# A change to a kernel

A Trainium2 kernel in Tile. Each change is traced through the code before it is run; then its result is given, and at the end why.

## The inputs

From the reference program:

~~~python
D_MODEL = 1024
BATCH = 1
SEQ = 512
DEPTH = 2
GRID_W = 64
CTX_LEN = 256
HEAD_DIM = 64
NA_HEADS = 8
NA_WIDTH = NA_HEADS * HEAD_DIM
WIN_R = 8
WIN_C = 16
GQA_Q_HEADS = 8
GQA_KV_HEADS = 2
GQA_GROUP = GQA_Q_HEADS // GQA_KV_HEADS
GQA_WIDTH = GQA_Q_HEADS * HEAD_DIM
GQA_KV_WIDTH = GQA_KV_HEADS * HEAD_DIM
Q_BLOCK = 128
ROPE_THETA = 10000.0
ROT_AXIS = HEAD_DIM // 2
EPS = 1e-6
SPLIT_SIZES = (NA_WIDTH, NA_WIDTH, GQA_KV_WIDTH, GQA_KV_WIDTH,
               NA_WIDTH, GQA_WIDTH, NA_WIDTH, GQA_WIDTH, D_MODEL, D_MODEL)
KV_COLS = 2 * NA_WIDTH + 2 * GQA_KV_WIDTH
IN_COLS = sum(SPLIT_SIZES)
kernel_name = "hybrid_na_gqa_prefix_dit"
_drawn_inputs = setup_inputs
def setup_inputs(seed: int = 0) -> dict:
    key = jax.random.key(seed)
    ks = jax.random.split(key, 16)
    f32 = jnp.float32
    nrm = lambda k, shape, s: jax.random.normal(k, shape, f32) * s
    return {
        "x": nrm(ks[0], (BATCH, SEQ, D_MODEL), 1.0),
        "c": nrm(ks[1], (BATCH, D_MODEL), 1.0),
        "ctx": nrm(ks[2], (BATCH, CTX_LEN, D_MODEL), 1.0),
        "c_ctx": nrm(ks[3], (D_MODEL,), 1.0),
        "w_ada": nrm(ks[4], (DEPTH, D_MODEL, 3 * D_MODEL), D_MODEL ** -0.5),
        "b_ada": nrm(ks[5], (DEPTH, 3 * D_MODEL), 0.02),
        "norm_g": 1.0 + nrm(ks[6], (DEPTH, D_MODEL), 0.05),
        "w_in": nrm(ks[7], (DEPTH, D_MODEL, IN_COLS), D_MODEL ** -0.5),
        "q_norm_a": 1.0 + nrm(ks[8], (DEPTH, HEAD_DIM), 0.05),
        "k_norm_a": 1.0 + nrm(ks[9], (DEPTH, HEAD_DIM), 0.05),
        "q_norm_b": 1.0 + nrm(ks[10], (DEPTH, HEAD_DIM), 0.05),
        "k_norm_b": 1.0 + nrm(ks[11], (DEPTH, HEAD_DIM), 0.05),
        "rpb": nrm(ks[12], (DEPTH, NA_HEADS, 2 * WIN_R - 1, 2 * WIN_C - 1), 0.1),
        "w_o_a": nrm(ks[13], (DEPTH, NA_WIDTH, D_MODEL), NA_WIDTH ** -0.5),
        "w_o_b": nrm(ks[14], (DEPTH, GQA_WIDTH, D_MODEL), GQA_WIDTH ** -0.5),
        "w_out": nrm(ks[15], (DEPTH, D_MODEL, D_MODEL), D_MODEL ** -0.5),
    }
def setup_inputs(seed=0):
    import zlib
    import numpy as np
    out = dict(_drawn_inputs(seed))
    spreads = {}
    factors = {'b_ada': 3.645,
     'norm_g': 3.98,
     'q_norm_a': 8.0,
     'k_norm_a': 8.0,
     'q_norm_b': 8.0,
     'k_norm_b': 8.0,
     'rpb': 8.0}
    for name, (base, spread) in spreads.items():
        noise = np.random.default_rng([zlib.crc32(name.encode()), seed]).standard_normal(out[name].shape)
        drawn = base * np.exp(spread * noise) if base else spread * noise
        out[name] = __import__('jax').numpy.asarray(drawn.astype(out[name].dtype))
    for name, factor in factors.items():
        out[name] = (out[name] * factor).astype(out[name].dtype)
    return out
~~~

## The kernel

This version passes the check below. Parts that the changes do not touch are left out, as marked.

~~~python
from contextlib import ExitStack
import concourse.bass as bass
import concourse.tile as tile
from concourse import mybir
from concourse._compat import with_exitstack
F32 = mybir.dt.float32
F32R = mybir.dt.float32r
BF16 = mybir.dt.bfloat16
AF = mybir.ActivationFunctionType
ALU = mybir.AluOpType
AX = mybir.AxisListType.X
DM = 1024
# ... lines 13 to 15 left out
HD = 64
GRID_W = 64
ROWS = 8
KT = DM // 128
EPS = 1e-6
NEG = -1.0e30
NP_NA = (7, 8)
STAGE_T = (1, 2)
NP_GQ = (10, 11)
NT_NA, NT_GQ = 2, 2
NA_POOL = (1, 3)
GQ_POOL = (1, 3)
# ... lines 28 to 36 stand in the diff
def R(ap):
    return ap.bitcast(F32R)
def F(ap):
    return ap.bitcast(F32)
@with_exitstack
def hybrid_kernel(es: ExitStack, tc, x, ctx, cvec, w_ada, w_ada0, small, gvec, w_in, w_o_a, w_o_b, w_out,
                  bias_int, bias_edge, rope, ident_d, out):
    nc = tc.nc
    V, S, G, T = nc.vector, nc.scalar, nc.gpsimd, nc.tensor
    cp = es.enter_context(tc.tile_pool(name="cp", bufs=1))
    bigp = es.enter_context(tc.tile_pool(name="bigp", bufs=9))
    wp = es.enter_context(tc.tile_pool(name="wp", bufs=8))
    sp = es.enter_context(tc.tile_pool(name="sp", bufs=3))
    ztp = es.enter_context(tc.tile_pool(name="ztp", bufs=2))
    drp = es.enter_context(tc.tile_pool(name="drp", bufs=1, space=bass.MemoryType.DRAM))
    uid = [0]
    def nm(s):
        uid[0] += 1
        return f"{s}_{uid[0]}"
    def big(name):
        return bigp.tile([128, 3072], F32, tag="big", name=nm(name))
    pm = {}
    def ps_pool(stack, kind, bufs, cols):
        pool = tc.tile_pool(name=nm("ps" + kind), bufs=bufs, space=bass.MemoryType.PSUM, reuse_waits="tile")
        pm[kind] = (stack.enter_context(pool), cols)
# ... lines 62 to 64 left out
    def open_ps(x=0, **kinds):
# ... lines 66 to 71 left out
        for kind, (bufs, cols) in kinds.items():
            ps_pool(pm["es"], kind, bufs, cols)
    def psw(n=512, kind="w"):
        if kind == "w":
            kind = "f" if pm["i"] % pm["n"] == 0 else "x"
            pm["i"] += 1
        pool, cols = pm[kind]
        return pool.tile([128, cols], F32, tag=kind, name=nm("ps" + kind))[:, :n]
    x0, ctx0 = x[0], ctx[0]
    o_lat = out[0].rearrange("(r c) d -> c r d", c=GRID_W)
    xs1 = drp.tile([NLAT, DM], F32, name="xs1")
    zs = drp.tile([128, 4, NTOK], F32, name="zs")
    gd = [drp.tile([16, 128], F32, name=f"gd{i}") for i in range(2)]
    cd = drp.tile([16, 128], F32, name="cd")
    gs = [drp.tile([128, 4, NTOK], F32, name=f"gs{c}") for c in range(4)]
    def x_src(t):
        if t < 4:
            return x0[128 * t:128 * t + 128, :]
        return ctx0[(t - 4) * 128:(t - 3) * 128, :]
    es_n = ExitStack()
    open_ps(x=5)
    ident = cp.tile([128, 128], F32, name="ident")
    st_es = ExitStack()
    stp = st_es.enter_context(tc.tile_pool(name="stp", bufs=1))
    crow = stp.tile([16, 128], F32, name="crow")
# ... lines 97 to 137 stand in the diff
        row = lambda a: a.unsqueeze(1).to_broadcast([128, 2, n])
# ... lines 139 to 174 stand in the diff
            cb[h] = pool.tile([128, 2, 512], F32, tag="cb", name=nm("cb"), bufs=1)
            for v in range(nv):
                src = cd[8 * v + 4 * h:8 * v + 4 * h + 4].rearrange("k p -> (k p)").unsqueeze(0)
                nc.sync.dma_start(cb[h][:, v, :], src.to_broadcast([128, 512]))
        def load_tile(h, i):
            cb["w"] = pool.tile([128, 512], F32, tag="rawb", name=nm("rawb"), bufs=2)
            nc.sync.dma_start(cb["w"], w_ada[l, h, i])
        def dot(h, i, v):
            if v == 0:
                load_tile(h, i)
            w = cb["w"]
            o = w if v == nv - 1 else pool.tile([128, 512], BF16, tag="junk", name=nm("junk"), bufs=1)
            behind(ON_DVE, lambda: V.tensor_tensor_reduce(o, w, cb[h][:, v, :], 1.0, 0.0, ALU.mult, ALU.add,
                                                          asum[:, i, h, v:v + 1]))
        res = []
        for h in halves:
            res += [lambda h=h: load(h)] + [lambda h=h, i=i, v=v: dot(h, i, v) for i in tiles for v in range(nv)]
        return res
    def ada_sum(a, b, nv):
        s = sp.tile([128, b - a, 2], F32, tag="as", name=nm("as"), bufs=1)
        V.tensor_tensor(s[:, :, 0:nv], asum[:, a:b, 0, 0:nv], asum[:, a:b, 1, 0:nv], ALU.add)
        return s
    def ada_mod(l):
        mod_finish(l, ada_sum(0, 16, 2).rearrange("p (a k) v -> p a k v", a=2), 0, 8)
    def ada_gate(l, nv):
        g = sp.tile([128, 2, 8], F32, tag="ag", name=nm("ag"), bufs=1)
        n = 8 * nv
        V.tensor_tensor(g[:, 0:nv], ada_sum(16, 24, nv)[:, :, 0:nv].rearrange("p k v -> p v k"),
                        gcol[:, 52 + 8 * l:60 + 8 * l].unsqueeze(1).to_broadcast([128, nv, 8]), ALU.add)
        V.tensor_scalar(g[:, 0:nv], g[:, 0:nv], 0.5, None, ALU.mult)
        nc.sync.dma_start(gd[l][0:n].rearrange("n p -> p n"), g[:, 0:nv].rearrange("p v k -> p (v k)"))
    def rstd(ss, n, eps_n, w):
        a = sp.tile([128, 8], F32, tag="rsa", name=nm("rsa"))
        G.tensor_scalar(a[:, :w], ss, eps_n, None, ALU.add)
        b = sp.tile([128, 8], F32, tag="rsb", name=nm("rsb"))
        G.tensor_tensor(b[:, :w], a[:, :w], ehalf[:, :w], ALU.pow)
        return b[:, :w]
    def make_hx(l, t, xt, hx, pool):
        full = pool.tile([128, 8, 128], F32, tag="full", name=nm("full"), bufs=2)
        ss = sp.tile([128, 1], F32, tag="ss1", name=nm("ss1"))
        S.activation(full.rearrange("p a b -> p (a b)"), xt, AF.Square, accum_out=ss)
        rs = rstd(ss, 1, DM * EPS, 1)
        y = pool.tile([128, DM], F32, tag="y", name=nm("y"), bufs=1)
        V.tensor_scalar(y, xt, rs, None, ALU.mult)
        v = 0 if t < 4 else 1
        full = pool.tile([128, 8, 128], F32, tag="full", name=nm("full"), bufs=2)
        for h in range(2):
            pt = psw(512, "t")
            for k in range(4):
                T.transpose(pt[:, 128 * k:128 * k + 128], y[:, 512 * h + 128 * k:512 * h + 128 * k + 128], ident)
            for k in range(4):
                kk = 4 * h + k
                S.activation(full[:, kk, :], pt[:, 128 * k:128 * k + 128], AF.Identity,
                             bias=modc[:, l, v, kk:kk + 1], scale=modc[:, l, v, 8 + kk:9 + kk])
            hi = hx[0][h].rearrange("p (k n) -> p k n", k=4)[:, :, 128 * t:128 * t + 128]
# ... lines 230 to 258 stand in the diff
        for k in range(k0, k0 + nk):
            raw = raw_tile()
            nc.sync.dma_start(raw[:, :n], src[128 * k:128 * k + 128, col0:col0 + n])
            hi = pool.tile([128, 512], F32R, tag="whi" + x, name=nm("whi"), bufs=bufs)
            S.copy(hi[:, :n], raw[:, :n])
            lo = pool.tile([128, 512], F32R, tag="wlo" + x, name=nm("wlo"), bufs=bufs)
            e = lo_eng(k)
            e.tensor_tensor(lo[:, :n], raw[:, :n], F(hi[:, :n]), ALU.subtract)
            res.append((hi, lo))
        return res
    def load_w2(src, col0, nk, lo_eng):
        res = []
        for i in range(nk // 2):
            raw = raw_tile()
            nc.sync.dma_start(raw.rearrange("p (k n) -> p k n", k=2),
                              src[256 * i:256 * i + 256, col0:col0 + 256].rearrange("(k p) n -> p k n", k=2))
            hi = wp.tile([128, 512], F32R, tag="whi", name=nm("whi"), bufs=8)
            S.copy(hi, raw)
            lo = wp.tile([128, 512], F32R, tag="wlo", name=nm("wlo"), bufs=8)
            lo_eng(i).tensor_tensor(lo, raw, F(hi), ALU.subtract)
            res += [(hi[:, c:c + 256], lo[:, c:c + 256]) for c in (0, 256)]
        return res
    pool_lo = lambda k: G
    bq_lo = lambda k: G if k % 4 == 0 else V
    mix_lo = lambda k: V if k % 2 == 1 else G
    def hx_k(hx, part, k):
        return hx[part][k // 4].rearrange("p (k n) -> p k n", k=4)[:, k % 4, :]
    def mm3(ps, lhs, rhs, first, last):
        T.matmul(ps, lhs[0], rhs[0], start=first, stop=False)
        T.matmul(ps, lhs[0], rhs[1], start=False, stop=False)
        T.matmul(ps, lhs[1], rhs[0], start=False, stop=last)
    def tok_mm(ps, w, n, a, t, k0, k1):
        for k in range(k0, k1):
            hi, lo = a(0, k), a(1, k)
            mm3(ps, (R(hi[:, 128 * t:128 * t + 128]), R(lo[:, 128 * t:128 * t + 128])),
                (w[k][0][:, :n], w[k][1][:, :n]), k == 0, k == KT - 1)
    def tok_proj(w, n, a, t, evac):
        ps = psw(n)
        tok_mm(ps, w, n, a, t, 0, KT)
        evac(t, ps)
        turn_late(hp["lag"])
    def chan_proj(w, f, a, n0, n1, evac):
        ps = psw(n1 - n0)
        nk = len(w)
        for k in range(nk):
            hi, lo = a(0, k), a(1, k)
# ... lines 305 to 324 stand in the diff
            behind(ON_PE, hp["late"].pop(0))
    def run(fill, n):
        for _ in range(min(n, len(fill))):
            fill.pop(0)()
    def head_rstd(ps, nh):
        sq = hp["p"].tile([128, 512], F32, tag="sq", name=nm("sq"), bufs=2)
        S.activation(sq[:, :64 * nh], ps, AF.Square)
        ss = sp.tile([128, 8], F32, tag="ss8", name=nm("ss8"))
        V.tensor_reduce(ss[:, :nh], sq[:, :64 * nh].rearrange("p (h d) -> p h d", d=64), AX, ALU.add)
        return rstd(ss[:, :nh], nh, HD * EPS, nh)
    def mul_heads(dst, ps, rs, nh):
        V.tensor_tensor(dst.rearrange("p (h d) -> p h d", d=64),
                        ps.rearrange("p (h d) -> p h d", d=64),
                        rs.unsqueeze(2).to_broadcast([128, nh, 64]), ALU.mult)
    def to_channels(*a):
        hp["late"].append(lambda: turn(*a))
    def turn(y, npair, dst, t, perm, g):
        n = 128 * npair
        pt = psw(n, "t")
        for j in range(npair):
            T.transpose(pt[:, 128 * j:128 * j + 128], y[:, 128 * j:128 * j + 128], ident)
        if perm and t in (0, 3):
            src = pt.rearrange("p (j s n) -> p j s n", j=npair, s=2)
# ... lines 348 to 352 left out
        else:
            c0 = 128 * t + (64 if perm and t < 4 else 0)
            src = pt.rearrange("p (j n) -> p j n", j=npair)
            d = dst[:, :, c0:c0 + 128]
        if g is None:
            S.copy(d, src)
        else:
            S.activation(d, src, AF.Copy, scale=g)
    def evac_na(dst, perm, g, bufs=2, copy=None):
        def f(t, ps):
            y = hp["p"].tile([128, 512], F32, tag="y", name=nm("y"), bufs=bufs)
            if copy is not None:
                copy(t)(y, ps)
                ps = y
            rs = head_rstd(ps, 8)
            mul_heads(y, ps, rs, 8)
            to_channels(y, 4, dst, t, perm, g)
        return f
    def split_v(ps, hi, lo, hi_src=None):
        S.copy(R(hi), ps)
        V.tensor_tensor(R(lo), ps, hi, ALU.subtract)
    def evac_va(dsts):
        def f(t, ps):
# ... lines 376 to 378 left out
            hi, lo = d[:, :, 0:4:3, :], d[:, :, 1:3, :]
            split_v(s, hi, lo)
        return f
    def rope_heads(npair, ps, rs, ta, tb, dst, t):
        nh, n = 2 * npair, 128 * npair
        y = hp["p"].tile([128, 512], F32, tag="ry", name=nm("ry"), bufs=2)
        mul_heads(y[:, :n], ps, rs, nh)
        r = hp["p"].tile([128, n], F32, tag=f"rr{npair}", name=nm("rr"), bufs=4 if npair == 1 else 3)
        yv = y[:, :n].rearrange("p (h d) -> p h d", d=64)
        rv = r[:, :n].rearrange("p (h d) -> p h d", d=64)
        V.tensor_tensor(rv, yv, ta.unsqueeze(1).to_broadcast([128, nh, 64]), ALU.mult)
        if tb is not None:
            G.tensor_tensor(yv, yv, tb.unsqueeze(1).to_broadcast([128, nh, 64]), ALU.mult)
            rg = r[:, :n].rearrange("p (g s j) -> p g s j", s=2, j=16)
# ... lines 393 to 399 stand in the diff
        a_hx = lambda part, k: hx_k(hx, part, k)
        spans = [(0, 512), (512, 768)] if first else [(0, 512)]
        W = w_in[l]
        nv = 2 if first else 1
        def gate_steps(halves, pool):
            return (ada_steps(l, range(16, 24), halves, nv, pool)
                    + ([lambda: ada_gate(l, nv)] if 1 in halves else []))
        gq = gcol[:, 48 + 2 * l:49 + 2 * l]
        gk = cp.tile([128, 1], F32, name=nm("gk"))
        V.tensor_scalar(gk, gcol[:, 49 + 2 * l:50 + 2 * l], 8.0, None, ALU.mult)
        att = {}
        def fill_chunks(col0, dst, spill, silu, eng):
            def evac(f, n0, n1, ps):
                if spill is None:
                    d = dst().rearrange("p (f n) -> p f n", f=4)[:, f, n0:n1]
                else:
                    d = ztp.tile([128, 512], F32, tag="zt", name=nm("zt"))[:, :n1 - n0]
                S.activation(d, ps, AF.Tanh, scale=0.5)
                if silu:
                    V.scalar_tensor_tensor(d, d, 1.0, ps, ALU.add, ALU.mult)
                if spill is not None:
                    nc.sync.dma_start(spill[:, f, n0:n1], d)
            res = []
            for i in range(2):
                st = {}
                def ld(i=i, st=st):
                    st["w"] = load_w2(W, col0 + 256 * i, KT, eng)
                res.append((ld, [lambda f=f, n0=n0, n1=n1, i=i, st=st:
                                 chan_proj(st["w"], f, a_hx, n0, n1, lambda f, a, b, ps: evac(2 * i + f, a, b, ps))
                                 for f in range(2) for n0, n1 in spans]))
            return res
        def in_order(chunks):
            res = [ld for ld, _ in chunks[:2]]
            for i, (_, pieces) in enumerate(chunks):
                res += pieces
                if i + 2 < len(chunks):
                    res.append(chunks[i + 2][0])
# ... lines 437 to 439 left out
        def g_chunks(c):
            col0 = (C_GA, C_GB, C_GA + 512, C_GB + 512)[c]
            return fill_chunks(col0, None, gs[c], False, mix_lo)
        gated = {}
        def hilo_tiles(name):
            return [big(name + part).rearrange("p (f n) -> p f n", f=4) for part in "hl"]
        def hilo(src, dst, fs):
            sv = src.rearrange("p (f n) -> p f n", f=4)
            for f in fs:
                S.copy(R(dst[0][:, f, :ntok]), sv[:, f, :ntok])
                G.tensor_tensor(R(dst[1][:, f, :ntok]), sv[:, f, :ntok], dst[0][:, f, :ntok], ALU.subtract)
        def load_tg(c):
            nc.sync.dma_start(tg[c].rearrange("p (f n) -> p f n", f=4)[:, :, :ntok], gs[c][:, :, :ntok])
        def o_chunks(br, prepare, evac):
            src = (w_o_a if br == "a" else w_o_b)[l]
            act = lambda part, k: gated[br][part][:, k, :]
            res = []
            for i in range(4):
                st = {}
                def ld(i=i, st=st):
                    st["w"] = load_w2(src, 256 * i, 4, mix_lo)
                pieces = [lambda f=f, n0=n0, n1=n1, i=i, st=st:
                          chan_proj(st["w"], f, act, n0, n1, lambda f, a, b, ps: evac(2 * i + f, a, b, ps))
                          for f in range(2) for n0, n1 in spans]
                res.append((ld, ([prepare] if i == 0 and prepare else []) + pieces))
            return res
        def prepare():
            gated["a"] = hilo_tiles("ga")
            hilo(za, gated["a"], range(4))
            for c in (0, 2):
                tg[c] = big("tg")
                load_tg(c)
        def tg_part(c, f, n0, n1):
            return tg[2 * (f // 4) + c].rearrange("p (f n) -> p f n", f=4)[:, f % 4, n0:n1]
        def evac_a(f, n0, n1, ps):
            a = tg_part(0, f, n0, n1)
            V.scalar_tensor_tensor(a, a, 1.0, ps, ALU.add, ALU.mult)
# ... lines 477 to 498 stand in the diff
            ev = evac_na(kav, False, gk, 5, lambda t: V.tensor_copy if t % 2 else S.copy)
            for t in range(5):
                ev(t, pss[t])
            hp["lag"] = 4
            bg = ada_steps(1, range(16), (0,), 2, hp["p"])
        else:
            hp["p"] = bgp_es.enter_context(tc.tile_pool(name=f"cp{l}", bufs=1, reuse_waits="tile"))
            w = load_w(W, C_AK, 512, KT, mix_lo)
            hp["lag"] = 2
            for t in range(6):
                tok_proj(w, 512, a_hx, t, evac_na(kav, False, gk, 4))
            bg = gate_steps((0, 1), hp["p"])
            run(bg, 1)
        per_bg = -(-len(bg) // (2 + qt))
        va = [big("va0"), big("va1")]
        w = load_w(W, C_AV, 512, KT, mix_lo)
        for t in range(6):
            tok_proj(w, 512, a_hx, t, evac_va(va))
            if first:
                if t == 0:
                    ev(5, pss[5])
# ... lines 520 to 522 left out
        qav = big("qa").rearrange("p (j n) -> p j n", j=4)
        w = load_w(W, C_AQ, 512, KT, mix_lo, own=hp["p"])
        za = big("za")
        fill = fill_chunks(C_AZ, lambda: za, None, True, mix_lo) + fill_chunks(C_BZ, None, zs, True, mix_lo)
# ... lines 527 to 531 left out
        for t in range(qt):
            tok_proj(w, 512, a_hx, t, evac_na(qav, True, gq, 5 if first else 4))
# ... lines 534 to 540 left out
        if True:
            def softmax_tail(p, n, r, pieces, eng=None):
                V.reciprocal(r, r)
                for i, (c0, c1) in enumerate(pieces):
                    if eng is None:
                        V.tensor_scalar(p[:, c0:c1], p[:, c0:c1], r[:, i:i + 1], 0.5, ALU.mult, ALU.mult)
                    else:
                        G.tensor_scalar(r[:, i:i + 1], r[:, i:i + 1], 0.5, None, ALU.mult)
                        G.tensor_tensor(p[:, c0:c1], p[:, c0:c1],
                                        r[:, i:i + 1].to_broadcast([128, c1 - c0]), ALU.mult)
            def transpose_split(blocks, n0=0, n1=512):
                pt = psw(512, "t")
                for src, c0 in blocks:
                    if c0 is None:
                        T.transpose(pt.rearrange("p (s n) -> p s n", n=64)[:, 0:8:7, :], src, ident)
                    else:
                        T.transpose(pt[:, c0:c0 + 128], src, ident)
                hi = att["p"].tile([128, 512], F32R, tag="pth", name=nm("pth"), bufs=att["nt"])
                lo = att["p"].tile([128, 512], F32R, tag="ptl", name=nm("ptl"), bufs=att["nt"])
                S.copy(hi[:, n0:n1], pt[:, n0:n1])
                V.tensor_tensor(lo[:, n0:n1], pt[:, n0:n1], F(hi[:, n0:n1]), ALU.subtract)
                return hi, lo
            def head_out(po, e, dst):
                n = dst.shape[-1]
                m, o = 64 * e, 64 * (1 - e)
                t1 = att["p"].tile([128, 512], F32, tag="ho", name=nm("ho"), bufs=1)
                S.copy(t1[m:m + 64, :n], po[o:o + 64, :n])
                V.tensor_tensor(t1[m:m + 64, :n], po[m:m + 64, :n], t1[m:m + 64, :n], ALU.add)
                G.tensor_tensor(dst, dst, t1[m:m + 64, :n], ALU.mult)
            def rows(a, half):
                return a[64 * half:64 * half + 64]
            def k_tile(e, zero):
                kh = att["p"].tile([128, 768], F32R, tag=f"kh{e}", name=nm("kh"), bufs=1)
                kl = att["p"].tile([128, 768], F32R, tag=f"kl{e}", name=nm("kl"), bufs=1)
                if zero:
                    V.tensor_scalar(rows(kl, 1 - e).rearrange("p (a b) -> p a b", b=128),
                                    rows(ident, 1 - e).unsqueeze(1).to_broadcast([64, 6, 128]),
                                    0.0, None, ALU.mult)
                return kh, kl
            def stage_k(src, e, kh, kl, dup):
                k = rows(src, e)
                V.tensor_copy(rows(kh, e), k)
                S.copy(rows(kh, 1 - e), k)
# ... lines 584 to 599 left out
            def ctx_scores(q, kh, kl):
                pss = ps_score()
# ... lines 602 to 613 left out
            def ctx_values(p, vsl, dst, e):
                hi, lo = transpose_split(
# ... lines 616 to 626 left out
            def open_att(name, width, n_p, n_t):
                st = ExitStack()
                att["p"] = st.enter_context(tc.tile_pool(name=name, bufs=2, reuse_waits="tile"))
# ... lines 630 to 644 left out
            def na_scores(h, q, kh, kl):
                load_bias(h)
                ps_ = []
                for i in range(4):
                    pss = ps_score()
# ... lines 650 to 666 left out
                    S.activation(p[:, :512], p[:, :512], AF.Exp, bias=mx[:, 0:1], scale=-1.0,
                                 accum_out=r[:, 0:1])
# ... lines 669 to 672 left out
            def na_values(h, ps_):
# ... lines 674 to 679 left out
                for k in range(2):
                    c0 = 256 + 128 * k
                    hi, lo = transpose_split(
# ... lines 683 to 686 left out
                hi, lo = transpose_split([(pe[:, 0:128], None), (p0[:, 0:128], 64), (p0[:, 128:256], 192),
# ... lines 688 to 691 left out
                hi, lo = transpose_split([(pe[:, 128:256], None), (p1[:, 128:256], 64), (p2[:, 0:128], 192),
# ... lines 693 to 751 left out
            gk = R(big("gk")).rearrange("p (a n) -> p a n", a=4)
            gkt = [(gk[:, 2 * e], gk[:, 2 * e + 1]) for e in range(2)]
            def evac_bkv(t, ps):
                rs = head_rstd(ps[:, 0:128], 2)
# ... lines 756 to 777 left out
            def evac_bq(t, ps):
                rs = head_rstd(ps, 8)
# ... lines 780 to 797 left out
            def gq_scores(q, kh, kl):
                ps_ = []
                for i in range(4):
                    pss = ps_score(768)
# ... lines 802 to 808 left out
                    softmax_tail(p, 768, r[:, 0:1], [(0, 768)], G if i in GQ_POOL else None)
                    ps_.append(p)
                    run(att["bg"], 1)
                return ps_
            def gq_values(h, ps_):
                e, kv = h % 2, h // 4
                def vsl(t):
                    return R(vb[:, t, kv, 64 * e:64 * e + 128])
                po = psw(512, "v")
                for k in range(6):
                    hi, lo = transpose_split([(pp[:, 128 * k:128 * k + 128], 128 * i)
                                              for i, pp in enumerate(ps_)])
                    T.matmul(po, vsl(k), hi, start=k == 0, stop=False)
                    T.matmul(po, vsl(k), lo, start=False, stop=k == 5)
# ... lines 823 to 825 left out
            def gq_first(h):
# ... lines 827 to 829 left out
                return ps_, ctx_scores(q, kh, kl) if first else None
            def early():
                for c in (1, 3):
                    tg[c] = big("tg")
# ... lines 834 to 836 left out
            bg = gate_steps((1,), att["p"]) if first else []
            pipeline(fill, 8, gq_first, values_of(zb, gq_values), early, bg)
            gq_es.close()
        with tc.tile_pool(name=f"mrg{l}", bufs=1, reuse_waits="tile") as mp:
            open_ps(x=5)
            extra = lambda name: mp.tile([128, 3072], F32, tag="extra", name=nm(name))
            gv = mp.tile([128, nv, DM], F32, tag="gate", name=nm("gate"), bufs=1)
            for v in range(nv):
                src = gd[l][8 * v:8 * v + 8].rearrange("k p -> (k p)").unsqueeze(0)
                nc.sync.dma_start(gv[:, v, :], src.to_broadcast([128, DM]))
            hilo(zb, gated["b"], [3])
            mg = []
            def evac_b(f, n0, n1, ps):
                a, b = tg_part(0, f, n0, n1), tg_part(1, f, n0, n1)
                V.scalar_tensor_tensor(b, b, 1.0, ps, ALU.add, ALU.mult)
                V.tensor_tensor(a, a, b, ALU.add)
                hi, lo = [m[:, f % 4, n0:n1] for m in mg[f // 4]]
                S.copy(R(hi), a)
                V.tensor_tensor(R(lo), a, hi, ALU.subtract)
            chunks = o_chunks("b", None, evac_b)
            chunks[0][0]()
            for i in range(4):
                if i < 3:
                    chunks[i + 1][0]()
                if i % 2 == 0:
                    mg.append(hilo_tiles("m"))
                for piece in chunks[i][1]:
                    piece()
            nt = 6 if first else 4
            xv = [a.rearrange("p (t n) -> p t n", t=3) for a in (big("xt0"), extra("xt1"))]
            xts = []
            for t in range(nt):
                xt = xv[t // 3][:, t % 3, :]
                nc.sync.dma_start(xt, x_src(t) if first else xs1[128 * t:128 * t + 128, :])
                xts.append(xt)
            a_m = lambda part, k: mg[k // 4][part][:, k % 4, :]
            bg = ada_steps(1, range(16), (1,), 2, mp) + [lambda: ada_mod(1)] if first else []
            run(bg, 1)
            per_bg = -(-len(bg) // nt)
            for n in range(2):
                w = load_w(w_out[l], 512 * n, 512, KT, mix_lo)
                def evac_o(t, ps, n=n):
                    cs = slice(512 * n, 512 * n + 512)
                    t1 = mp.tile([128, 512], F32, tag="t1", name=nm("t1"), bufs=2)
                    V.tensor_tensor(t1, ps, gv[:, 0 if t < 4 else 1, cs], ALU.mult)
                    xt = xts[t]
                    V.tensor_tensor(xt[:, cs], xt[:, cs], t1, ALU.add)
                    if not first:
                        nc.sync.dma_start(o_lat[16 * t:16 * t + 16][:, :, cs], xt[:, cs])
                    elif n == 1:
                        if t < 4:
                            nc.sync.dma_start(xs1[128 * t:128 * t + 128, :], xt)
                        late.append(lambda: make_hx(1, t, xt, nxt(), mp))
                late = []
                for t in range(nt):
                    tok_proj(w, 512, a_m, t, evac_o)
# ... lines 893 to 924 stand in the diff
_OUTS = [((1, 512, 1024), 'float32')]
def _layout(inputs):
    import numpy as np
    d = {k: np.asarray(v) for k, v in inputs.items()}
    rpb = d.pop('rpb')
    d['cvec'] = np.concatenate([d['c'].reshape(8, 128), d['c_ctx'].reshape(8, 128)])
    d['x'] = d['x'].reshape(1, ROWS, GRID_W, DM).transpose(0, 2, 1, 3).reshape(1, NLAT, DM)
    a0 = d['w_ada'][0].reshape(8, 128, 3, 8, 128)[:, :, :2]
    parts = []
    for k0, k1 in PARTS:
        a = a0[:, :, :, k0:k1].transpose(1, 0, 2, 3, 4).reshape(128, k1 - k0, 2048)
        parts.append(a.transpose(1, 0, 2))
    d['w_ada0'] = np.concatenate(parts)
# ... lines 938 to 954 left out
    row, col = (tok % 8).astype(np.float32), (tok // 8).astype(np.float32)
    cs, sn = [], []
    for pos in (row, col):
        ang = pos[:, None] * inv[None, :]
        cc, ss = np.cos(ang).astype(np.float32), np.sin(ang).astype(np.float32)
        cs += [cc, cc]
        sn += [ss, -ss]
    tab = np.stack([np.concatenate(cs, 1), np.concatenate(sn, 1)])
    d['rope'] = np.ascontiguousarray(tab.reshape(2, 4, 128, 64).transpose(2, 0, 1, 3))
    d['ident'] = np.eye(128, dtype=np.float32)
    return d
def kernel(**inputs):
# ... lines 967 to 974 left out
    for name in _INS:
        a = _np.ascontiguousarray(inputs[name])
        arrays[f"in_{name}_dram"] = a
        args.append(nc.dram_tensor(f"in_{name}_dram", a.shape, _mybir.dt.from_np(a.dtype), kind="ExternalInput").ap())
    for i, (shape, dtype) in enumerate(_OUTS):
        dt = _mybir.dt.from_np(_np.dtype(dtype))
        args.append(nc.dram_tensor(f"out_{i}_dram", shape, dt, kind="ExternalOutput").ap())
# ... lines 982 to 986 left out
~~~

## The check

Each version is built for the chip and then run in the instruction-level simulator with its race detector on. The run must end, and the outputs must be finite and agree with the reference within bounds. A version can fail by a data race, a semaphore race, a deadlock, NaN or inf, wrong values, a read of memory that it has not written, or a refusal by the build. The simulator fills memory that was never written with NaN and refuses most reads of bytes that still belong to an earlier tile. Tile gives a tile its slot at its first write; tiles of one tag take their slots in the order in which the code first writes them, while other ready work may be reordered; a deadlock over slots is found when the kernel is built.

## Change 1, to the kernel above

~~~diff
--- before.py
+++ after.py
@@ -28,9 +28,10 @@
 GATES = (3, 3)
 PRE_NA, PRE_GQ = 1, 2
 ON_PE, ON_DVE = mybir.EngineType.PE, mybir.EngineType.DVE
+ON_ACT, ON_POOL = mybir.EngineType.Activation, mybir.EngineType.Pool
 AT = (2, 3)
-PARTS = ((0, 1), (1, 3), (3, 5), (5, 7), (7, 8))
-START = 2
+PARTS = ((0, 1), (1, 2), (2, 4), (4, 6), (6, 8))
+TURN = (1, 3)
 XB, RX = 6, 2
 C_AK, C_AV, C_BKV, C_AQ, C_BQ, C_AZ, C_BZ, C_GA, C_GB = (
     0, 512, 1024, 1280, 1792, 2304, 2816, 3328, 4352)
@@ -97,41 +98,69 @@
     stg = stp.tile([68, 128], F32, name="stg")
     hx0 = [[big("hx") for _ in range(2)] for _ in range(2)]
     yT = [big("yT") for _ in range(2)]
-    xts0 = []
+    xts0, xe0 = [], []
     npool = es_n.enter_context(tc.tile_pool(name="nrm", bufs=2, reuse_waits="tile"))
     def load_x(t):
-        xt = npool.tile([128, DM], F32, tag="x", name=nm("x"), bufs=XB)
-        nc.sync.dma_start(xt, x_src(t))
-        xts0.append(xt)
-    load_x(0)
+        xe = npool.tile([128, DM + 1], F32, tag="x", name=nm("x"), bufs=XB)
+        G.memset(xe[:, DM:DM + 1], (DM * EPS) ** 0.5)
+        xe0.append(xe)
+        xts0.append(xe[:, 0:DM])
+        nc.sync.dma_start(xts0[t], x_src(t))
     S.dma_start(ident, ident_d)
     S.dma_start(stg, small)
+    load_x(0)
     nc.sync.dma_start(crow, cvec)
     load_x(1)
+    ada_w, raw0 = {}, []
+    def ada_load(k):
+        w = (npool.tile([128, 2048], F32, tag="rawx", name=nm("rawx"), bufs=RX) if k % 2 == 0
+             else big("rawy")[:, 0:2048])
+        nc.sync.dma_start(w, w_ada0[k])
+        ada_w[k] = w
+    def raw_tile():
+        return wp.tile([128, 512], F32, tag="raw", name=nm("raw"), bufs=3)
+    def load_raw(k):
+        raw0.append(raw_tile())
+        nc.sync.dma_start(raw0[k], w_in[0][128 * k:128 * k + 128, C_AK:C_AK + 512])
+    ada_load(0)
+    load_raw(0)
+    for t in range(2, 6):
+        load_x(t)
+    for k in (1, 2):
+        ada_load(k)
+        load_raw(k)
+    ada_load(3)
     ehalf = cp.tile([128, 8], F32, name="ehalf")
     G.memset(ehalf, -0.5)
     cth = stp.tile([16, 128], F32, name="cth")
-    S.activation(cth, crow, AF.Tanh, scale=0.5)
     csl = stp.tile([16, 128], F32, name="csl")
-    V.scalar_tensor_tensor(csl, cth, 1.0, crow, ALU.add, ALU.mult)
-    V.tensor_scalar(csl, csl, 0.5, None, ALU.mult)
     asum = cp.tile([128, 24, 2, 2], F32, name="asum")
     scol = stp.tile([128, 8, 32], F32, name="scol")
+    gcol = cp.tile([128, 68], F32, name="gcol")
+    bsc = cp.tile([128, 2, 8], F32, name="bsc")
+    g32 = cp.tile([128, 2, 8], F32, name="g32")
+    zero = stp.tile([128, 256], F32, name="zero")
+    V.memset(zero, 0.0)
     V.memset(scol, 0.0)
-    pt = psw(16, "t")
-    T.transpose(pt, csl, ident[0:16, 0:16])
-    V.tensor_copy(scol[:, :, 0:2], pt.rearrange("p (v k) -> p k v", v=2))
-    gcol = cp.tile([128, 68], F32, name="gcol")
-    pt = psw(68, "t")
-    T.transpose(pt, stg, ident[0:68, 0:68])
-    V.tensor_copy(gcol, pt)
-    bsc = cp.tile([128, 2, 8], F32, name="bsc")
-    V.tensor_scalar(bsc, gcol[:, 0:32].rearrange("p (l a k) -> p l a k", l=2, a=2)[:, :, 1, :], 1.0, None, ALU.add)
-    g32 = cp.tile([128, 2, 8], F32, name="g32")
-    V.tensor_scalar(g32, gcol[:, 32:48].rearrange("p (l k) -> p l k", l=2), 32.0, None, ALU.mult)
+    def wake(n, cols):
+        pt = psw(512, "t")
+        for i in range(n):
+            T.matmul(pt[:, :cols], zero[:, 0:128], zero[:, :cols], start=True, stop=True)
+    def silu_a():
+        S.activation(cth, crow, AF.Tanh, scale=0.5)
+        V.scalar_tensor_tensor(csl, cth, 1.0, crow, ALU.add, ALU.mult)
+        V.tensor_scalar(csl, csl, 0.5, None, ALU.mult)
+    def silu_b():
+        pt = psw(16, "t")
+        T.transpose(pt, csl, ident[0:16, 0:16])
+        V.tensor_copy(scol[:, :, 0:2], pt.rearrange("p (v k) -> p k v", v=2))
+    def constants():
+        pt = psw(68, "t")
+        T.transpose(pt, stg, ident[0:68, 0:68])
+        V.tensor_copy(gcol, pt)
+        V.tensor_scalar(bsc, gcol[:, 0:32].rearrange("p (l a k) -> p l a k", l=2, a=2)[:, :, 1, :], 1.0, None, ALU.add)
+        V.tensor_scalar(g32, gcol[:, 32:48].rearrange("p (l k) -> p l k", l=2), 32.0, None, ALU.mult)
     modc = cp.tile([128, 2, 2, 16], F32, name="modc")
-    def raw_tile():
-        return wp.tile([128, 512], F32, tag="raw", name=nm("raw"), bufs=3)
     def mod_finish(l, sums, k0, k1):
         n = k1 - k0
         sh, sc = modc[:, l, :, k0:k1], modc[:, l, :, 8 + k0:8 + k1]
@@ -139,36 +168,33 @@
         V.tensor_tensor(sh, sums[:, 0].rearrange("p k v -> p v k"), row(gcol[:, 16 * l + k0:16 * l + k1]), ALU.add)
         V.tensor_tensor(sc, sums[:, 1].rearrange("p k v -> p v k"), row(bsc[:, l, k0:k1]), ALU.add)
         V.tensor_tensor(sc, sc, row(g32[:, l, k0:k1]), ALU.mult)
-    def ada_load(q, pool):
-        ws, (k0, k1) = [], PARTS[q]
-        for k in range(k0, k1):
-            w = (pool.tile([128, 2048], F32, tag="rawx", name=nm("rawx"), bufs=RX) if k % 2 == 0
-                 else big("rawy")[:, 0:2048])
-            nc.sync.dma_start(w, w_ada0[k])
-            w = w.rearrange("p (i n) -> p i n", n=256 * (k1 - k0))
-            ws += [w[:, i, :] for i in range(w.shape[1])]
-        return ws
     ada_row = []
-    def ada_part(q, ws, pool):
+    def ada_part(q):
         k0, k1 = PARTS[q]
         m = k1 - k0
         pt = psw(256 * m, "t")
-        for i, w in enumerate(ws):
+        ws = [(ada_w[k].rearrange("p (i n) -> p i n", n=256 * m), i) for k in range(k0, k1) for i in range(8 // m)]
+        for i, (w, c) in enumerate(ws):
             j = i % 4
-            T.matmul(pt[32 * j:32 * j + 32], scol[:, i, :], w, start=i < 4, stop=i > 3)
-        row = pool.tile([128, 512], F32, tag="row", name=nm("row"), bufs=1)
-        S.copy(row[:, :256 * m], pt)
-        return row
-    def ada_turn(q, row, pool):
+            T.matmul(pt[32 * j:32 * j + 32], scol[:, i, :], w[:, c, :], start=i < 4, stop=i > 3)
+        def rest():
+            row = npool.tile([128, 512], F32, tag="row", name=nm("row"), bufs=1)
+            S.copy(row[:, :256 * m], pt)
+            ada_row.append(row)
+        return rest
+    def ada_turn(q):
         k0, k1 = PARTS[q]
         m = k1 - k0
+        row = ada_row.pop()
         pt = psw(256 * m, "t")
         for f in range(2 * m):
             T.transpose(pt[:, 128 * f:128 * f + 128], row[:, 128 * f:128 * f + 128], ident)
-        sums = pool.tile([128, 2, 2, 2], F32, tag="sums", name=nm("sums"))
-        V.tensor_reduce(sums.rearrange("p a f v -> p (a f) v") if m == 2 else sums[:, :, 0],
-                        pt.rearrange("p (f j v) -> p f v j", f=2 * m, j=4)[:, :, 0:2, :], AX, ALU.add)
-        mod_finish(0, sums[:, :, 0:m], k0, k1)
+        def rest():
+            sums = npool.tile([128, 2, 2, 2], F32, tag="sums", name=nm("sums"))
+            V.tensor_reduce(sums.rearrange("p a f v -> p (a f) v") if m == 2 else sums[:, :, 0],
+                            pt.rearrange("p (f j v) -> p f v j", f=2 * m, j=4)[:, :, 0:2, :], AX, ALU.add)
+            mod_finish(0, sums[:, :, 0:m], k0, k1)
+        return rest
     def ada_steps(l, tiles, halves, nv, pool):
         cb = {}
         def load(h):
@@ -230,29 +256,37 @@
             lo = hx[1][h].rearrange("p (k n) -> p k n", k=4)[:, :, 128 * t:128 * t + 128]
             V.tensor_copy(R(hi), full[:, 4 * h:4 * h + 4, :])
             V.tensor_tensor(R(lo), full[:, 4 * h:4 * h + 4, :], hi, ALU.subtract)
-    def start_y(t, pool, yT):
-        xt = xts0[t]
-        junk = pool.tile([128, DM], F32, tag="junk", name=nm("junk"), bufs=1)
+    def start_ss(t):
+        junk = npool.tile([128, DM + 1], F32, tag="junk", name=nm("junk"), bufs=1)
         ss = sp.tile([128, 1], F32, tag="ss1", name=nm("ss1"))
-        S.activation(junk, xt, AF.Square, accum_out=ss)
-        rs = rstd(ss, 1, DM * EPS, 1)
-        V.tensor_scalar(xt, xt, rs, None, ALU.mult)
-        for h in range(2):
-            pt = psw(512, "t")
-            for k in range(4):
-                T.transpose(pt[:, 128 * k:128 * k + 128], xt[:, 512 * h + 128 * k:512 * h + 128 * k + 128], ident)
-            d = yT[h].rearrange("p (k n) -> p k n", k=4)[:, :, 128 * t:128 * t + 128]
-            (S.copy if h else V.tensor_copy)(d, pt.rearrange("p (k n) -> p k n", k=4))
-    def start_mod(k, yT, hx, cuts):
+        S.activation(junk, xe0[t], AF.Square, accum_out=ss)
+        def rest():
+            G.tensor_tensor(ss, ss, ehalf[:, 0:1], ALU.pow)
+            V.tensor_scalar(xts0[t], xts0[t], ss, None, ALU.mult)
+        return rest
+    def start_turn(t, h):
+        pt = psw(512, "t")
+        for k in range(4):
+            T.transpose(pt[:, 128 * k:128 * k + 128], xts0[t][:, 512 * h + 128 * k:512 * h + 128 * k + 128], ident)
+        return lambda copy: copy(yT[h].rearrange("p (k n) -> p k n", k=4)[:, :, 128 * t:128 * t + 128],
+                                 pt.rearrange("p (k n) -> p k n", k=4))
+    def start_mod(k, n0, n1, eng=None):
         d = yT[k // 4].rearrange("p (k n) -> p k n", k=4)[:, k % 4, :]
-        hi, lo = hx_k(hx, 0, k), hx_k(hx, 1, k)
-        for n0, n1 in zip(cuts, cuts[1:]):
-            for v, (c0, c1) in enumerate(((n0, min(n1, 512)), (max(n0, 512), n1))):
-                if c0 < c1:
-                    V.tensor_scalar(d[:, c0:c1], d[:, c0:c1], modc[:, 0, v, 8 + k:9 + k], modc[:, 0, v, k:k + 1],
-                                    ALU.mult, ALU.add)
-            S.copy(R(hi[:, n0:n1]), d[:, n0:n1])
-            (G if k % 3 == 2 else V).tensor_tensor(R(lo[:, n0:n1]), d[:, n0:n1], hi[:, n0:n1], ALU.subtract)
+        hi, lo = hx_k(hx0, 0, k), hx_k(hx0, 1, k)
+        for v, (c0, c1) in enumerate(((n0, min(n1, 512)), (max(n0, 512), n1))):
+            if c0 < c1:
+                V.tensor_scalar(d[:, c0:c1], d[:, c0:c1], modc[:, 0, v, 8 + k:9 + k], modc[:, 0, v, k:k + 1],
+                                ALU.mult, ALU.add)
+        S.copy(R(hi[:, n0:n1]), d[:, n0:n1])
+        return lambda e: e.tensor_tensor(R(lo[:, n0:n1]), d[:, n0:n1], hi[:, n0:n1], ALU.subtract)
+    def split_hi(raw):
+        hi = wp.tile([128, 512], F32R, tag="whi", name=nm("whi"), bufs=8)
+        S.copy(hi, raw)
+        return hi
+    def split_lo(raw, hi, eng):
+        lo = wp.tile([128, 512], F32R, tag="wlo", name=nm("wlo"), bufs=8)
+        eng.tensor_tensor(lo, raw, F(hi), ALU.subtract)
+        return hi, lo
     def load_w(src, col0, n, nk, lo_eng, k0=0, own=None, bufs=8):
         pool, x = (wp, "") if own is None else (own, "x")
         res = []
@@ -305,20 +339,17 @@
             mm3(ps, (w[k][0][:, 128 * f:128 * f + 128], w[k][1][:, 128 * f:128 * f + 128]),
                 (R(hi[:, n0:n1]), R(lo[:, n0:n1])), k == 0, k == nk - 1)
         evac(f, n0, n1, ps)
-    def start_mods(k):
-        cuts = (0, 256, 512, 768) if k < START else (0, 768)
-        for i in range(len(cuts) - 1):
-            start_mod(k, yT, hx0, cuts[i:i + 2])
     hp = {"late": [], "lag": 0}
     def behind(engine, fn):
         ins = nc.cur_bb.bb.instructions
         n = len(ins)
-        last = next(i.name for i in ins[::-1] if i.engine == engine)
+        last = next((i.name for i in ins[::-1] if i.engine == engine), None)
         fn()
         for i in nc.cur_bb.bb.instructions[n:]:
             if i.engine == engine:
-                tc.add_manual_dep(i, last, mybir.DependencyInfo(
-                    mybir.DependencyClass.NoSync, mybir.DependencyReason.DATA), reason="program order")
+                if last is not None:
+                    tc.add_manual_dep(i, last, mybir.DependencyInfo(
+                        mybir.DependencyClass.NoSync, mybir.DependencyReason.DATA), reason="program order")
                 last = i.name
     def turn_late(n):
         while len(hp["late"]) > n:
@@ -393,7 +424,7 @@
             yg = y[:, :n].rearrange("p (g s j) -> p g s j", s=2, j=16)
             V.tensor_tensor(rg, rg, yg[:, :, ::-1, :], ALU.add)
         to_channels(r, npair, dst, t, False, None)
-    def layer(l, hx, nxt, mid):
+    def layer(l, hx, nxt, start):
         first = l == 0
         ntok = NTOK if first else NLAT
         qt = 6 if first else 4
@@ -477,22 +508,7 @@
         bgp_es = ExitStack()
         kav = big("ka").rearrange("p (j n) -> p j n", j=4)
         if first:
-            w, pss = [], [psw() for t in range(6)]
-            for q, (k0, k1) in enumerate(PARTS):
-                mid(q, lambda: w.extend(load_w(W, C_AK, 512, k1 - k0, mix_lo, k0)))
-                for k in range(k0, k1):
-                    start_mods(k)
-                for t in range(6):
-                    mm = lambda: tok_mm(pss[t], w, 512, a_hx, t, k0, k1)
-                    if t < AT[0] + 1:
-                        mm()
-                    else:
-                        behind(ON_PE, mm)
-                    if q + 1 < len(PARTS):
-                        if t == AT[0]:
-                            behind(ON_PE, lambda: ada_row.append(ada_part(q + 1, ada_w.pop(q + 1), npool)))
-                        elif t == AT[1]:
-                            behind(ON_PE, lambda: ada_turn(q + 1, ada_row.pop(), npool))
+            w, pss = start()
             es_n.close()
             st_es.close()
             hp["p"] = bgp_es.enter_context(tc.tile_pool(name=f"cp{l}", bufs=1, reuse_waits="tile"))
@@ -893,32 +909,116 @@
                     run(bg, per_bg)
                     run(late, len(late) - 1)
                 run(late, len(late))
-    ada_w = {}
-    def start_part(q, load):
-        if q == 0:
-            ada_w[0] = ada_load(0, npool)
-            load()
-            for t in range(2, 6):
-                load_x(t)
-            ada_w[1] = ada_load(1, npool)
-            for t in range(2):
-                start_y(t, npool, yT)
-        else:
-            load()
-            if q + 1 < len(PARTS):
-                ada_w[q + 1] = ada_load(q + 1, npool)
-            else:
-                nc.sync.dma_start(cd, csl)
-        if q == 0:
-            ada_turn(0, ada_part(0, ada_w.pop(0), npool), npool)
-            for t in range(2, 6):
-                start_y(t, npool, yT)
+    def in_turn(fn):
+        for e in (ON_PE, ON_DVE, ON_ACT, ON_POOL):
+            fn = lambda e=e, fn=fn: behind(e, fn)
+        fn()
+    def start():
+        w, pss, later = [], [], list(range(1, 6))
+        def prod(k, t):
+            if k == 0:
+                pss.append(psw())
+            tok_mm(pss[t], w, 512, lambda part, k: hx_k(hx0, part, k), t, k, k + 1)
+        def body():
+            wake(6, 256)
+            norm0 = start_ss(0)
+            silu_a()
+            norm1 = start_ss(1)
+            norm0()
+            silu_b()
+            constants()
+            out0 = start_turn(0, 0)
+            wake(1, 256)
+            row0 = ada_part(0)
+            out0(S.copy)
+            norm1()
+            out1 = start_turn(1, 0)
+            hi0 = split_hi(raw0[0])
+            row0()
+            mod0 = ada_turn(0)
+            wake(3, 256)
+            out1(V.tensor_copy)
+            norm2 = start_ss(2)
+            mod0()
+            lo = start_mod(0, 0, 256)
+            w.append(split_lo(raw0[0], hi0, V))
+            norm2()
+            norm3 = start_ss(3)
+            out2 = start_turn(2, 0)
+            lo(V)
+            prod(0, 0)
+            norm4 = start_ss(4)
+            norm3()
+            prod(0, 1)
+            out3 = start_turn(3, 0)
+            out2(V.tensor_copy)
+            norm5 = start_ss(5)
+            norm4()
+            out4 = start_turn(4, 0)
+            out3(S.copy)
+            lo = start_mod(0, 256, 512)
+            norm5()
+            prod(0, 2)
+            out4(S.copy)
+            out5 = start_turn(5, 0)
+            lo(V)
+            prod(0, 3)
+            row1 = ada_part(1)
+            out5(V.tensor_copy)
+            hi1 = split_hi(raw0[1])
+            row1()
+            lo = start_mod(0, 512, 768)
+            mod1 = ada_turn(1)
+            prod(0, 4)
+            lo(V)
+            mod1()
+            los = [start_mod(1, 0, 256)]
+            w.append(split_lo(raw0[1], hi1, V))
+            prod(0, 5)
+            out = start_turn(0, 1)
+            los += [start_mod(1, 256, 512)]
+            los.pop(0)(V)
+            out(S.copy)
+            los += [start_mod(1, 512, 768)]
+            los.pop(0)(V)
+            los.pop(0)(V)
+            load_raw(3)
+            ada_load(4)
+            for k in range(1, KT):
+                q = next(i for i, (k0, k1) in enumerate(PARTS) if k0 <= k < k1)
+                more = k == PARTS[q][0] and q + 1 < len(PARTS)
+                pieces = [(256 * i, 256 * i + 256) for i in range(3)]
+                for t in range(6):
+                    prod(k, t)
+                    if more and t == TURN[0]:
+                        row = ada_part(q + 1)
+                        row()
+                    if more and t == TURN[1]:
+                        ada_turn(q + 1)()
+                    if k + 1 < KT:
+                        if k == 1:
+                            if t > 2:
+                                start_mod(k + 1, *pieces.pop(0))(V)
+                        elif t < 3:
+                            start_mod(k + 1, *pieces.pop(0))(V)
+                        if t == 2:
+                            w.append(split_lo(raw0[k + 1], split_hi(raw0[k + 1]), V))
+                    if k < 4 and (k > 1 or t == 0) and t % 3 == 0 and later:
+                        start_turn(later.pop(0), 1)(S.copy)
+                    if t == 4 and k + 3 < KT:
+                        load_raw(k + 3)
+                        if k + 4 < KT:
+                            ada_load(k + 4)
+                if k == 3:
+                    nc.sync.dma_start(cd, csl)
+        in_turn(body)
+        return w, pss
     hx1 = []
     def nxt():
         if not hx1:
             hx1.extend([[big("hx") for _ in range(2)] for _ in range(2)])
         return hx1
-    layer(0, hx0, nxt, start_part)
+    layer(0, hx0, nxt, start)
     layer(1, hx1, None, None)
 _INS = ['x', 'ctx', 'cvec', 'w_ada', 'w_ada0', 'small', 'gvec', 'w_in', 'w_o_a', 'w_o_b', 'w_out',
         'bias_int', 'bias_edge', 'rope', 'ident']
~~~

### Trace

1. Hunks in order.
- Constants: `ON_ACT, ON_POOL` are new. `PARTS` becomes (0,1),(1,2),(2,4),(4,6),(6,8), `TURN` is new and `START` goes.
- Prologue: x tiles become [128, 1025] with a memset column. `ada_load(k)` and `load_raw(k)` are issued early (tags rawx, big, raw). A [128,256] `zero` tile and `wake` are added.
- `ada_part`/`ada_turn`: split into PE work and a returned evacuation (`rest`), over tag "t" PSUM.
- `start_ss`, `start_turn`, `start_mod`, `split_hi`, `split_lo`: also split, with deferred second halves.
- `behind`: `last` may be None.
- `layer`: takes `start`, which returns `w, pss`.
- `start()`: a hand-ordered body over yT, hx0, pss and w, with PE, DVE, ACT and Pool each chained by `in_turn`.

2. Does the new `PARTS` match the layout of `w_ada0`? `_layout` writes m chunks of 2048 per part, that is 8 inputs × 256m columns. For m=1 a chunk has 8 pieces of 256 columns; for m=2, 4 pieces of 512. `for k in range(k0, k1) for i in range(8 // m)` gives 8 pieces in input order both times. The layout agrees.

3. Epsilon column: `G.memset(xe[:, DM:DM + 1], (DM * EPS) ** 0.5)` and a Square over all 1025 columns sum to Σx² + DM·EPS. The DMA fills columns 0..1023 only, so the halves are disjoint. Then `G.tensor_tensor(ss, ss, ehalf[:, 0:1], ALU.pow)` works in SBUF only, which the Trainium skill's GPSIMD page needs, since that engine has no PSUM access. `ehalf` is memset before the body runs. This holds.

4. Can the "t" tag lock? The lines that set up the "t" pool are left out, so the buffer count is not printed; six `pss` of 8 banks leave at most two. With two:
- `out0`'s tile is live, `wake(1)` takes the other and is never read, and `ada_part(0)` reuses it.
- `out0(S.copy)` frees one for `out1`, and `row0()` frees one for `mod0`.
- `wake(3, 256)` finds `out1` and `mod0` both live. PE waits for `out1(V.tensor_copy)`, which needs only earlier PE transposes and earlier DVE work.

There is no cycle there. Later pairs (`out2`/`out3`, `out3`/`out4`, `out5`/`row1`) hold at most two. Inside the loop each tile is evacuated at once.

5. Input slots.
- raw has 3 buffers: `load_raw(3)` follows both reads of `raw0[0]`; `load_raw(4)`, at k=1 t=4, follows both reads of `raw0[1]`.
- rawx has 2: chunk 4 takes chunk 0's slot after `ada_part(0)`.
- big: 4 hx, 2 yT and rawy 1, 3, 5 make nine; rawy 7, at k=3, can take chunk 1's slot, read by `ada_part(1)`.
- Part 3, at k=2, needs chunks 4 and 5, loaded by k=1. Part 4, at k=4, needs chunks 6 and 7, loaded at k=2 and k=3.

No shortage shows.

6. Deferred low halves for k=0. `start_mod` writes `hi` and returns `lambda e: e.tensor_tensor(R(lo[:, n0:n1]), ...)`; `lo` is written only when that lambda is called. `prod(0, t)` calls `tok_mm`, which reads `lo[:, 128 * t:128 * t + 128]`, and `mm3` uses it in `T.matmul(ps, lhs[1], rhs[0], ...)`. Is each call placed before its reader?
- Columns 0..255: `lo(V)` comes before `prod(0, 0)` and `prod(0, 1)`. These are written.
- Columns 256..511: the sequence is `lo = start_mod(0, 256, 512)`, `norm5()`, `prod(0, 2)`, `out4(S.copy)`, `out5 = start_turn(5, 0)`, `lo(V)`, `prod(0, 3)`. `prod(0, 2)` reads lo columns 256..383 before `lo(V)` is traced.
- Columns 512..767: `lo = start_mod(0, 512, 768)`, `mod1 = ada_turn(1)`, `prod(0, 4)`, `lo(V)`. `prod(0, 4)` reads columns 512..639 before their write.

7. Could another write supply those bytes? The tile is `hx0[1][0]`, and k=0 covers its columns 0..767. Its only earlier write is the first `lo(V)`, to 0..255. No other printed line names that range, and the removed `start_mods` calls were what filled it before the products.

Could scheduling move the DVE write ahead? Dependencies are recorded in trace order, so the later write becomes a write-after-read on the matmul and must follow it. The slot is not a refilled one either: before this read the written big tiles are yT[0], the rawy chunks and hx0, within nine slots. The bytes are therefore unwritten on every schedule. As that order is recorded, this is not a race.

8. The k=1 pieces: the three `los` are all popped with V before the loop's `prod(1, 0)`. In the loop `start_mod(...)(V)` calls the lambda at once. For k=1, `ada_turn(2)()` at t=3 precedes `start_mod(2, 0, 256)` at the same t. These hold.

9. Second halves of yT. `later` is 1..5. Pops fall at k=1 t=0 (token tile 1), k=2 t=0 and 3 (tiles 2 and 3), k=3 t=0 and 3 (tiles 4 and 5). At k=3, `start_mod(4, 512, 768)` runs at t=2 and reads yT[1] columns 512..767. Tile 5's columns 640..767 are copied only at t=3. That is a second read before the write, later in the run.

10. `behind` with `last` None only skips the first edge. Each `in_turn` chain follows trace order, and steps 4 and 5 found no reverse wait. SBUF growth is a few floats per x tile and for `junk`, and 1 KiB for `zero`; the total cannot be formed from the printed lines.

11. Ranking: `prod(0, 2)` is met first and is certain; `prod(0, 4)` and the k=3 `start_mod` come after it. The build has no printed reason to refuse, and no lock was found. The expected failure is a TensorE read of lo columns 256..383 that nothing has written. The NaN fill could surface the same fault as NaN, but its direct form is an unwritten read.

Verdict before the run: it reads memory that it has not written, or goes out of bounds (chance of passing: 3 in 100).

### Result

The version read memory that it had not written, or went out of bounds.

~~~text
RuntimeError: Attempt to read data for sbuf tensor gcol_146 (id: 33) accessed memory that's uninitialized
~~~

## Trying a fix

The message names `gcol_146`, the constants tile. `layer` traces `V.tensor_scalar(gk, gcol[:, 49 + 2 * l:50 + 2 * l], ...)` before its `w, pss = start()`. Change 1 moved `V.tensor_copy(gcol, pt)` from the prologue into `constants()`, which runs inside `start()`. With l=0, column 49 is therefore read before anything writes it. The trace missed this. `gk` is first used in `evac_na`, so its multiply can follow `start()`, which keeps the new body order; the second layer needs its own copy of the line. The same slip stands at three more places: `prod(0, 2)` and `prod(0, 4)` precede their `lo(V)` (step 6), and tile 5's upper channels reach yT[1] after `start_mod(4, 512, 768)` (step 9). Each write must be traced before its reader.

~~~diff
--- before.py
+++ after.py
@@ -438,5 +438,4 @@
         gq = gcol[:, 48 + 2 * l:49 + 2 * l]
         gk = cp.tile([128, 1], F32, name=nm("gk"))
-        V.tensor_scalar(gk, gcol[:, 49 + 2 * l:50 + 2 * l], 8.0, None, ALU.mult)
         att = {}
         def fill_chunks(col0, dst, spill, silu, eng):
@@ -510,4 +509,5 @@
         if first:
             w, pss = start()
+            V.tensor_scalar(gk, gcol[:, 49 + 2 * l:50 + 2 * l], 8.0, None, ALU.mult)
             es_n.close()
             st_es.close()
@@ -520,4 +520,5 @@
         else:
             hp["p"] = bgp_es.enter_context(tc.tile_pool(name=f"cp{l}", bufs=1, reuse_waits="tile"))
+            V.tensor_scalar(gk, gcol[:, 49 + 2 * l:50 + 2 * l], 8.0, None, ALU.mult)
             w = load_w(W, C_AK, 512, KT, mix_lo)
             hp["lag"] = 2
@@ -959,8 +960,8 @@
             lo = start_mod(0, 256, 512)
             norm5()
+            lo(V)
             prod(0, 2)
             out4(S.copy)
             out5 = start_turn(5, 0)
-            lo(V)
             prod(0, 3)
             row1 = ada_part(1)
@@ -970,6 +971,6 @@
             lo = start_mod(0, 512, 768)
             mod1 = ada_turn(1)
+            lo(V)
             prod(0, 4)
-            lo(V)
             mod1()
             los = [start_mod(1, 0, 256)]
@@ -1004,5 +1005,5 @@
                         if t == 2:
                             w.append(split_lo(raw0[k + 1], split_hi(raw0[k + 1]), V))
-                    if k < 4 and (k > 1 or t == 0) and t % 3 == 0 and later:
+                    if k < 4 and t % 3 == 0 and later:
                         start_turn(later.pop(0), 1)(S.copy)
                     if t == 4 and k + 3 < KT:
~~~

Each reader now follows its write. The upper-half turns fall at k=1 (tiles 1 and 2), k=2 (3 and 4) and k=3, t=0 (tile 5), before the piece at t=2. The moved `lo(V)` calls wait only for earlier ScalarE copies, so the four chains stay acyclic. No tile is added, and each extra turn at k=1 is evacuated at once. The remaining risk is a further fault in left-out lines, chiefly PSUM counts or the SBUF total. Chance of passing: 85 in 100.

The patched version passed the check.

The pass confirms the patch as a whole; it was not run on a chip. No run tested the `lo(V)` or yT[1] hunks alone. The patch cures the fault and gives up no part of the change; layer 0's `gk` multiply is traced after `start()`, and so behind the write of `gcol`. "wait only for earlier ScalarE copies" is false: `lo(V)` also needs the VectorE result of `start_mod`, and after `norm5()` follows its multiply in the VectorE chain.

## Why change 1 failed

The check's rule decides: a VectorE read of SBUF bytes never written is refused. Tile orders a write traced later behind the read, so no schedule helps. Before the change the prologue's transpose and copy stood ahead of every `layer` call. A chip would be harmed too: by the code, `gk` would take whatever SBUF held, and `turn` applies it as the scale of the layer-0 keys in `kav`.

The trace in hindsight. The outcome was reached by a wrong cause. Steps 6 and 7 decided it, with the unwritten `lo`; no step followed the moved write of `gcol` to its reader in `layer`.

False: step 11, "`prod(0, 2)` is met first": the `gcol` read precedes `start()`, hence every `prod`. Step 1 also omitted the move of the `gcol`, `bsc` and `g32` writes.

The further faults, columns 256..383 and 512..639 of `lo` and tile 5 of yT[1] at k=3, follow from the code but were not run to. The patched version mends all three.

Step 4 rested on the left-out setup of the "t" pool.

To carry over. When setup writes move from straight-line code into a function called later, list every reader of each moved tile, including lines in other functions that run before the call, and check that each still comes after the write.
